# Two layers of parallel retention and mLSTM heads, with separate sample tokens

A Trainium2 kernel in Tile, and a series of changes to it. Each change is traced through the code, then its result is given.

The kernel walks SEQ = 2048 tokens in NTB = 4 blocks of four 128-token chunks, and takes each block through DEPTH = 2 layers in which four retention heads and four mLSTM heads work side by side. TensorE multiplies inputs and weights that are split into high and low float32r parts; the accumulators are PSUM banks that `pt` hands out and `drop` takes back. Python generators (`ret_unit`, `m_unit`, `conv_unit`, `norm_unit` and others) issue the follow-up work on VectorE, ScalarE and GpSimd, and `Sched` models engine times to decide when each generator resumes and which engine `tt` and `cp` pick. The order of data and the semaphores come from the framework. Slot reuse is kept free of deadlock by counters such as `use`, `fly` and `done_with`, which limit how many tiles of a tag are open.

## The inputs

The reference program's inputs, by name, type and shape:

~~~text
x_prompt: float32 [1, 2048, 1024]
x_sample: float32 [8, 1, 1024]
state_ret: float32 [2, 8, 4, 128, 128]
state_mlstm_C: float32 [2, 8, 4, 128, 128]
state_mlstm_n: float32 [2, 8, 4, 128]
state_mlstm_m: float32 [2, 8, 4]
state_conv: float32 [2, 8, 3, 1024]
w_in: float32 [2, 1024, 4616]
conv_w: float32 [2, 4, 1024]
conv_b: float32 [2, 1024]
b_i: float32 [2, 4]
b_f: float32 [2, 4]
g_ret: float32 [2, 512]
g_m: float32 [2, 512]
w_out: float32 [2, 1024, 1024]
ln_g: float32 [2, 1024]
ln_b: float32 [2, 1024]
~~~

## The kernel

This version passes the check below. Parts that the changes do not touch are left out, as marked.

~~~python
from collections import deque
import numpy as np
import concourse.bass as bass
import concourse.tile as tile
from concourse import mybir
F32 = mybir.dt.float32
F32R = mybir.dt.float32r
AF = mybir.ActivationFunctionType
ALU = mybir.AluOpType
PSUM = bass.MemoryType.PSUM
DRAM = bass.MemoryType.DRAM
P = 128
D = 1024
NK = 8
SEQ = 2048
TB = 512
NCB = TB // P
NTB = SEQ // TB
H = 4
HD = 128
NS = 8
DEPTH = 2
ALPHA = float((2 * DEPTH) ** 0.25)
EPS = 1e-5
ORDER = ["R1", "V0", "Q0", "R2", "Q1", "V1", "Q2", "R0", "V2", "Q3", "R3", "V3"]
PAST_LEN = 16384
ISQ = float(HD ** -0.5)
GAM = [1.0 - 2.0 ** (-5.0 - h) for h in range(H)]
NSLOT = 10
NSTAGE = 9
SAMPLE_HEADS = {(0, 0): (0, 3), (1, 0): (1, 2), (1, 1): (0, 3), (2, 1): (1, 2)}
BLOCK = -1.0
SEM = 0.1
LOSLACK = 2.0
LEAD = 4
CUT = 832
LAT = {
    "VV": 0.05, "VA": 0.04, "VP": 0.06, "VG": 0.08, "VD": 0.1, "AV": 0.04, "AA": 0.05, "AP": 0.06, "AG": 0.08, "AD": 0.1,
    "GV": 0.04, "GA": 0.04, "GG": 0.08, "GP": 0.06, "GD": 0.1, "PV": 0.22, "PA": 0.22, "PG": 0.25, "PP": 0.0, "PD": 0.2,
    "DV": 0.05, "DA": 0.05, "DG": 0.08, "DP": 0.06, "DD": 0.05,
}
OVERLAP = dict(V=0.08, A=0.1, G=0.0)
MARGIN = 0.05
LEAST = dict(acc=2, pa=1, pb=1, pc=2)
MOST = dict(acc=3, pa=2, pb=2, pc=4)
class Sched:
    def __init__(self):
        self.t = 0.0
        self.free = dict(V=0.0, A=0.0, G=0.0, D=0.0)
        self.held = dict(V=deque(maxlen=12), G=deque(maxlen=12))
        self.wr = {}
        self.rd = {}
        self.al = {}
        self.keyed = set()
        self.rings = {}
        self.q = []
        self.bg = []
    def key(self, ap):
        name = ap.tensor.name
        return (name, ap.offset) if name in self.keyed else name
    def note_alloc(self, tag, bufs, ap):
        ring = self.rings.setdefault(tag, deque(maxlen=bufs))
        if len(ring) == bufs:
            self.al[ap.tensor.name] = self.idle(ring[0])
        ring.append(ap.tensor.name)
    def idle(self, name):
        return max(self.wr.get(name, (0.0,))[0], self.rd.get(name, 0.0), self.al.get(name, 0.0))
    def seen(self, key, eng):
        t, e = self.wr.get(key, (0.0, eng))
        return t + LAT[e + eng]
    def start(self, eng, out, ins, ready):
        t = ready
        for a in ins:
            t = max(t, self.seen(self.key(a), eng))
        k = self.key(out)
        return max(t, self.seen(k, eng), self.rd.get(k, 0.0), self.al.get(k, 0.0))
    def done(self, eng, out, ins, end):
        self.wr[self.key(out)] = (end, eng)
        for a in ins:
            k = self.key(a)
            self.rd[k] = max(self.rd.get(k, 0.0), end + SEM)
    def port(self, eng, s):
        for a, e in self.held["G" if eng == "V" else "V"]:
            if a <= s < e:
                s = e
        return s
    def op(self, eng, out, ins, dur, lock):
        s = self.start(eng, out, ins, self.free[eng])
        if lock:
            s = self.port(eng, s)
            self.held[eng].append((s, s + dur))
        self.free[eng] = s + dur - OVERLAP[eng]
        self.done(eng, out, ins, s + dur)
    def finish(self, eng, out, ins, dur, lock=False):
        s = self.start(eng, out, ins, self.free[eng])
        return (self.port(eng, s) if lock else s) + dur
    def at(self, *aps):
        t = 0.0
        for a in aps:
            t = max(t, self.seen(self.key(a), "P"))
        return t + MARGIN
    def add(self, gen):
        try:
            d = next(gen)
        except StopIteration:
            return
        self.q.append([d, gen])
    def pump(self):
        for f in self.bg:
# ... lines 110 to 122 left out
    def wait(self, cond):
        n = 0
        while not cond():
            self.t += 0.1
            self.pump()
            n += 1
            assert n < 5000, "schedule does not proceed"
def cols(ap):
    n = 1
    for s in ap.shape[1:]:
        n *= s
    return n
def cost(eng, name, out, ins, power=False):
    n = cols(ins[0]) if name in ("bn_stats", "reduce_sum") else cols(out)
    wide = sum(1 for a in ins if a.space != PSUM and (cols(a) > 1 or cols(out) == 1))
    local = all(a.space != PSUM for a in ins)
    ptr = sum(1 for a in ins[1:] if cols(a) == 1 and n > 1)
    if eng == "V":
        if name == "bn_aggr":
            return 0.18, False
        if name == "tensor_tensor_scan":
            return 0.2 + n / 480.0, False
        if name == "reciprocal":
            return 0.155 + n / 120.0, False
        copy = name == "tensor_copy" and local
        dur = 0.15 + 0.06 * min(ptr, 1) + n / (1920.0 if copy else 960.0)
        return dur, local and (wide > 1 or copy) and n > 1
    if eng == "A":
        base = 0.16 if name == "copy" and not local else 0.19 if name == "copy" else 0.205
        return base + (0.18 if ptr > 1 else 0.09 if ptr else 0.0) + n / 1200.0, False
    if name == "memset":
        return 0.13 + n / 400.0, False
    if name == "tensor_copy":
        return 0.18 + n / 400.0, True
    return (0.55 if power else 0.18 + n / 460.0), True
class Eng:
    def __init__(self, S, eng, kind):
        self.S, self.eng, self.kind = S, eng, kind
    def __getattr__(self, name):
        fn = getattr(self.eng, name)
        def call(*args, **kw):
            aps = [a for a in list(args) + list(kw.values()) if hasattr(a, "tensor")]
            out, ins = aps[0], aps[1:]
            power = self.kind == "G" and "pow" in str(kw.get("op", args[-1]))
            self.S.op(self.kind, out, ins, *cost(self.kind, name, out, ins, power))
            return fn(*args, **kw)
        return call
def build(tc, I, O):
    nc = tc.nc
    S = Sched()
    V, A, G = Eng(S, nc.vector, "V"), Eng(S, nc.scalar, "A"), Eng(S, nc.gpsimd, "G")
    pools = []
    def pool(name, space=None):
        cm = tc.tile_pool(name=name, bufs=1, space=space) if space is not None else tc.tile_pool(name=name, bufs=1)
        pools.append(cm)
        return cm.__enter__()
    sb = pool("sb")
    ps = pool("ps", PSUM)
    dr = pool("dr", DRAM)
    def st(shape, tag, bufs=1, dt=F32):
        t = sb.tile(shape, dt, tag=tag, name=tag, bufs=bufs)
        S.note_alloc(tag, bufs, t)
        return t
    def bank():
        free = [i for i in range(8) if i not in held]
        return min((S.idle(S.rings["bank%d" % i][0]) if "bank%d" % i in S.rings else 0.0, i) for i in free)
    def pt(tag):
        _, i = bank()
        t = ps.tile([P, 512], F32, tag="bank%d" % i, name=tag, bufs=1)
        S.note_alloc("bank%d" % i, 1, t)
        held[i] = t
        use[tag].append(t)
        return t
    use = dict(acc=[], pa=[], pb=[], pc=[], sT=[], kT=[], kk=[], srow=[])
    held = {}
    def full(tag):
        if len(use[tag]) >= MOST[tag]:
            return True
        others = sum(max(0, LEAST[o] - len(use[o])) for o in LEAST if o != tag)
        return 8 - len(held) <= others or bank()[0] > S.t
    def drop(tag, t):
        use[tag].remove(t)
        for i in [i for i in held if held[i] is t]:
            del held[i]
    def ldma(out, in_):
        size = 1
        for d in out.shape:
            size *= d
        s = max(S.free["D"], S.t) + 4.0 * size / 320e3
        S.free["D"] = s
        S.done("D", out, [in_], s + 2.0)
        nc.sync.dma_start(out=out, in_=in_)
    def tt(out, a, b, op, slack=0.0):
        v = S.finish("V", out, [a, b], *cost("V", "tensor_tensor", out, [a, b]))
        g = S.finish("G", out, [a, b], *cost("G", "tensor_tensor", out, [a, b]))
        (V if v + slack <= g else G).tensor_tensor(out, a, b, op)
    def cp(out, a):
        v = S.finish("V", out, [a], *cost("V", "tensor_copy", out, [a]))
        c = S.finish("A", out, [a], *cost("A", "copy", out, [a]))
        if c <= v + 0.2:
            A.copy(out, a)
        else:
            V.tensor_copy(out, a)
    def pe(out, lhsT, rhs, dur):
        ins = [a for a in (lhsT, rhs) if a.tensor.name not in S.keyed]
        k = S.key(out)
        t = max(S.t, S.rd.get(k, 0.0), S.al.get(k, 0.0))
        for a in ins:
            t = max(t, S.seen(S.key(a), "P"))
        S.t = t + dur
        S.done("P", out, ins, S.t)
    def mmr(out, lhsT, rhs, start, stop, beside=False):
        nc.tensor.matmul(out, lhsT=lhsT, rhs=rhs, start=start, stop=stop)
        pe(out, lhsT, rhs, 0.02 if beside else max(cols(rhs) / 2230.0, 0.11 * lhsT.shape[-1] / 128.0))
    def mmf(out, lhsT, rhs, start=True, stop=True, beside=False):
        nc.tensor.matmul(out, lhsT=lhsT, rhs=rhs, start=start, stop=stop)
        dur = max(cols(rhs) / 580.0, 0.26 * lhsT.shape[-1] / 128.0 if cols(rhs) < 16 else 0.22)
        pe(out, lhsT, rhs, 0.02 if beside else dur)
    def tr(out, in_, ident):
        nc.tensor.transpose(out, in_, ident)
        pe(out, in_, ident, 0.11)
# ... lines 244 to 247 left out
    mdec = [consts[:, (3 + h) * P:(4 + h) * P] for h in range(H)]
    vsc = [consts[:, 7 * P + h:7 * P + h + 1] for h in range(H)]
    epr = [consts[:, 7 * P + 4 + h:7 * P + 5 + h] for h in range(H)]
    ones = st([P, 1], "ones")
    mhalf = st([P, 1], "mhalf")
    epsc = st([P, 1], "epsc")
    zr = st([H, P], "zr")
    vones = [st([P, HD + 1], f"m_v{i}") for i in range(6)]
    fly = dict(R=0, M=0, v=0, tok=0, sy=0, lock=0, th=0, op=0)
    bmask = st([72, NS + P], "bmask")
    KR = st([72, P], "KR", dt=F32R)
    VR = st([72, P], "VR", dt=F32R)
# ... lines 260 to 268 left out
    CN = [[st([P, HD + 1], f"C{l}{h}") for h in range(H)] for l in range(DEPTH)]
# ... lines 270 to 272 left out
    x1d = [dr.tile([P, D], F32, tag=f"x1d{c}", name=f"x1d{c}", bufs=1) for c in range(NCB)]
    xs1d = dr.tile([NS, D], F32, tag="xs1d", name="xs1d", bufs=1)
# ... lines 275 to 278 left out
    def grp(key, ap, n, scale=None, ks=range(NK)):
        first.setdefault(key, {})
        if key[1:] not in lows:
            tag = "low%d%s" % key[1:]
            lows[key[1:]] = dr.tile([NK, P, n], F32, tag=tag, name=tag, bufs=1)
        for k in ks:
            first[key][k] = len(jobs)
            jobs.append(("w", ap, k, n, scale, key))
    def xjob(b, c, halves=(0, 1)):
        for s in halves:
            first["x", b, c] = len(jobs)
            jobs.append(("x", I["xT"][b * NCB + c], s, 512, None, (b, c)))
# ... lines 291 to 323 left out
    L = dict(dma=0, split=0, inuse=0, need=0, staged=0)
# ... lines 325 to 330 left out
    def samples_use(key):
        heads = SAMPLE_HEADS.get(key[0:2], ())
        if key[2][0] == "O":
            return len(heads) > 0 and 0 not in heads
        return int(key[2][1]) in heads
    def can_stage(n):
        ring = S.rings.get("stage", ())
        for i in range(n):
            q = L["staged"] + i
            if q >= NSTAGE and (q - NSTAGE not in done_with or S.idle(ring[i]) > S.t):
                return False
        return True
    def stage(src):
        t = st([P, 512], "stage", NSTAGE)
        ldma(out=t[:, 0:src.shape[-1]], in_=src)
        L["staged"] += 1
        return t, L["staged"] - 1
# ... lines 348 to 363 left out
    def split_x(j):
        _, ap, k, n, _, (b, c) = jobs[j]
        if b > 0 and not phases[b - 1, DEPTH - 1]["o1"][c]:
            return
        [(t, q)] = stg.pop(j)
        t = t.rearrange("p (k t) -> p k t", t=P)
        hi = xh[:, 4 * k:4 * k + 4, c * P:(c + 1) * P]
        lo = xl[:, 4 * k:4 * k + 4, c * P:(c + 1) * P]
        cp(hi, t)
        L["split"] += 1
        def low():
            tt(lo, t, hi.bitcast(F32), ALU.subtract)
            done_with.add(q)
            phases[b, 0][("x", "xb")[k], c] = S.at(hi, lo)
        late.append((S.at(hi) - 0.1, low))
    def split_w(j):
        _, ap, k, n, sc, key = jobs[j]
# ... lines 381 to 383 left out
        w = (st([P, 512], "wh", NSLOT, F32R), st([P, 512], "wl", NSLOT, F32R))
        hi, lo = w[0][:, 0:n], w[1][:, 0:n]
        urgent = j < L["need"] + 5
        g = None if sc is None else gout[sc][:, k:k + 1]
        if sc is not None:
            A.activation(hi, t[:, 0:n], AF.Identity, scale=g)
        elif urgent:
            cp(hi, t[:, 0:n])
        else:
            A.copy(hi, t[:, 0:n])
        L["split"] += 1
        L["inuse"] += 1
        if rest:
            (tl, ql), = rest
            if j not in raw:
                done_with.add(q)
            def low():
                cp(lo, tl[:, 0:n])
                done_with.add(ql)
                wslot[j] = (hi, lo)
            late.append((S.at(tl), low))
            return
        def low():
            if sc is None:
                tt(lo, t[:, 0:n], hi.bitcast(F32), ALU.subtract, 0.0 if urgent else LOSLACK)
            else:
                V.scalar_tensor_tensor(lo, t[:, 0:n], g, hi.bitcast(F32), ALU.mult, ALU.subtract)
            if j not in raw:
                done_with.add(q)
            wslot[j] = (hi, lo)
            keep.append((S.at(lo), lows[key[1:]][k], lo.bitcast(F32)))
        late.append((S.at(hi) - 0.1, low))
    def loader():
        load()
        if keep and keep[0][0] <= S.t:
            _, dst, src = keep.popleft()
            ldma(out=dst, in_=src)
        if late and late[0][0] <= S.t:
            late.popleft()[1]()
        j = L["split"]
        if j >= L["dma"] or len(late) > 3 or S.t < S.at(stg[j][0][0]) or not (S.free["A"] <= S.t + 0.5 or j < L["need"] + 5):
            return
        (split_x if jobs[j][0] == "x" else split_w)(j)
    S.bg.append(loader)
    def until(t):
        while S.t < t:
            S.t = min(t, S.t + 0.1)
            S.pump()
    def slot(key, k):
        j = L["need"] = first[key][k]
        S.wait(lambda: j in wslot)
        return wslot[j]
    def free_slot(key, k):
        j = first[key][k]
        del wslot[j]
        freed.add(j)
        L["inuse"] -= 1
    def mmw(out, lhsT, rhs, w, start, stop):
        until(S.at(w))
        mmr(out, lhsT, rhs, start, stop)
        S.pump()
    def acc_tile():
        S.wait(lambda: not full("acc"))
        return pt("acc")
# ... lines 448 to 462 left out
    def accum_w(key, out, c0, last):
        for k in range(NK):
            hi, lo = slot(key, k)
            mmw(out, hi[:, c0:c0 + P], xh[:, k, :], hi, k == 0, False)
            mmw(out, hi[:, c0:c0 + P], xl[:, k, :], hi, False, False)
            mmw(out, lo[:, c0:c0 + P], xh[:, k, :], lo, False, k == NK - 1)
            if last:
                free_slot(key, k)
            yield k
    def accum_q(key, out, t0, n):
        ph = phases[key[0:2]]
        if key[1:] == (0, ORDER[0]):
            for c in range(t0 // P, (t0 + n) // P):
                S.wait(lambda: ("xb", c) in ph)
                until(ph["xb", c])
        for k in range(NK):
            hi, lo = slot(key, k)
            mmw(out, hi[:, 384:512], xh[:, k, t0:t0 + n], hi, k == 0, False)
            mmw(out, hi[:, 384:512], xl[:, k, t0:t0 + n], hi, False, False)
            mmw(out, lo[:, 384:512], xh[:, k, t0:t0 + n], lo, False, k == NK - 1)
            yield k
# ... lines 484 to 498 left out
    def alone(part):
        make, end = part
        a = make()
        for _ in a[1]:
            pass
        end(a[0])
    def s_rows(key, n):
# ... lines 506 to 511 left out
        for r in range(2):
            group = js[4 * r:4 * r + 4]
            while (any(j not in raw or S.at(raw[j][0]) > S.t for j in group)
                   or r == 0 and (L["split"] <= js[2] or full("pc") or len(use["srow"]) >= 2 or flag not in sp)):
                yield BLOCK
            if r == 0:
                pc = pt("pc")
                rows = st([NS, 512], "srow", 2)
                use["srow"].append(rows)
            for i, j in enumerate(group):
                t, q = raw.pop(j)
                mmf(pc[32 * i:32 * i + NS, 0:n], src[:, 4 * r + i, :], t[:, 0:n], r == 0, r == 1, i > 0)
                if j in wslot or j in freed or key[0] > 0 and j < L["split"]:
                    done_with.add(q)
        yield S.t
        A.copy(rows[:, 0:n], pc[96:96 + NS, 0:n])
        yield S.at(rows)
        for i in (2, 1, 0):
            V.tensor_tensor(rows[:, 0:n], pc[32 * i:32 * i + NS, 0:n], rows[:, 0:n], ALU.add)
        drop("pc", pc)
        S.add(dict(R=s_ret, Q=s_conv, V=s_ml, O=s_out)[g[0]](sp, h, rows))
    def q_unit(ph, h, acc, t0, n):
        rq = ph["rq"].get(h)
        if rq is None:
            rq = ph["rq"][h] = st([P, TB], "r_q", 2)
        sl = slice(t0, t0 + n)
        cos, sin = ph["ropeT"][:, 0, sl], ph["ropeT"][:, 1, sl]
        while fly["th"]:
            yield BLOCK
        fly["th"] = 1
        t = st([P, TB], "c_th", 1)[:, 0:n]
        V.tensor_tensor(rq[:, sl], acc[:, 0:n], cos, ALU.mult)
        V.tensor_tensor(t[0:64], acc[64:128, 0:n], sin[64:128], ALU.mult)
        V.tensor_tensor(t[64:128], acc[0:64, 0:n], sin[0:64], ALU.mult)
        drop("acc", acc)
        yield S.at(t) - 0.3
        tt(rq[:, sl], rq[:, sl], t, ALU.add)
        fly["th"] = 0
        for c in range(t0 // P, (t0 + n) // P):
            ph["rq"][h, c] = rq[:, c * P:(c + 1) * P]
    def ret_unit(ph, h, c, acc):
        b, l = ph["b"], ph["l"]
        cos = ph["rope"][:, 0, c, :]
        sin = ph["rope"][:, 1, c, :]
        fly["R"] += 1
        e = st([P, 384], "r_e", 2)
        cp(e, acc[:, 0:384])
        drop("acc", acc)
        yield S.at(e)
        rot = st([P, P], "r_rot", 4)
        t2 = st([P, P], "r_t2", 2)
        V.scalar_tensor_tensor(t2[:, 0:64], e[:, 64:128], -1.0, sin, ALU.mult, ALU.mult)
        tt(t2[:, 64:128], e[:, 0:64], sin, ALU.mult)
        tt(rot.rearrange("p (a d) -> p a d", a=2), e[:, 0:P].rearrange("p (a d) -> p a d", a=2),
           cos.unsqueeze(1).to_broadcast([P, 2, 64]), ALU.mult)
        gate = st([P, HD], "r_g", 4)
        A.activation(gate, e[:, 256:384], AF.Tanh, scale=0.5)
        vv = st([P, HD], "r_v", 4)
        A.mul(vv, e[:, 128:256], vsc[h])
        yield min(S.at(rot, t2), S.t + 0.6)
        tt(rot, rot, t2, ALU.add)
        V.scalar_tensor_tensor(gate, gate, 1.0, e[:, 256:384], ALU.add, ALU.mult)
        yield S.at(rot)
        while full("pa") or len(use["kT"]) >= 2:
            yield BLOCK
        pa = pt("pa")
        tr(pa[:, 0:P], rot, ident)
        kT = st([P, P], "r_kT", 2)
        use["kT"].append(kT)
        cp(kT, pa[:, 0:P])
        yield S.at(kT)
        while len(use["sT"]) >= 3 or (h, c) not in ph["rq"] or S.at(ph["rq"][h, c]) > S.t:
            yield BLOCK
        qT = ph["rq"][h, c]
        mmf(pa[:, 256:384], kT, qT)
        drop("kT", kT)
        sT = st([P, P], "sT", 3)
        use["sT"].append(sT)
        V.tensor_tensor(sT, pa[:, 256:384], mdec[h], ALU.mult)
        drop("pa", pa)
        yield S.at(sT, vv)
        start = b == 0 and c == 0
        Sx = Sret[l][h]
        while full("pb") or ph["rs"][h] != c or (not start and S.at(Sx) > S.t):
            yield BLOCK
        pb = pt("pb")
        mmf(pb[:, 256:384], rot, vv)
        mmf(pb[:, 0:P], sT, vv, True, start)
        if not start:
            mmf(pb[:, 0:P], qT, Sx, False, True)
        drop("sT", sT)
        stt = st([P, 6], "bst", 3)
        mv = st([P, 2], "bmv", 3)
        fac = st([P, 1], "fac", 3)
        V.bn_stats(stt, pb[:, 0:P])
        V.bn_aggr(mv, stt)
        if start:
            V.tensor_copy(Sx, pb[:, 256:384])
        else:
            V.scalar_tensor_tensor(Sx, Sx, float(GAM[h] ** P), pb[:, 256:384], ALU.mult, ALU.add)
        ph["rs"][h] = c + 1
        if (b, c) == (NTB - 1, NCB - 1):
            ldma(out=O["ret_p"][l, h], in_=Sx)
        yield S.at(mv)
        G.tensor_tensor(fac, mv[:, 1:2], epr[h], ALU.add)
        G.tensor_tensor(fac, fac, mhalf, ALU.pow)
        yield S.at(fac)
        A.mul(gate, gate, fac)
        yield S.at(gate)
        V.scalar_tensor_tensor(ph["y"][c][:, h * HD:(h + 1) * HD], pb[:, 0:P], mv[:, 0:1], gate,
                               ALU.subtract, ALU.mult)
        drop("pb", pb)
        ph["yr"][c] += 1
        fly["R"] -= 1
    def conv_unit(ph, h, which, acc):
        b, l = ph["b"], ph["l"]
        U = st([P, TB + 3], "c_U", 2)
        hl = halo[l][:, h, which, :]
        cp(U[:, 3:TB + 3], acc)
        drop("acc", acc)
        if b == 0:
            G.memset(U[:, 0:3], 0.0)
# ... lines 634 to 642 left out
        a = st([P, TB], "c_q" if which == 0 else "c_k", 1)
        A.activation(a, U[:, 3:TB + 3], AF.Identity, bias=cw[:, 4:5], scale=cw[:, 3:4])
        for j in range(3):
            yield S.at(a) - 0.3
# ... lines 647 to 651 left out
        th = st([P, TB], "c_th", 1)
        A.activation(th, a, AF.Tanh, scale=0.5)
        yield S.at(th) - 0.2
        V.scalar_tensor_tensor(a, th, 1.0, a, ALU.add, ALU.mult)
# ... lines 656 to 671 left out
    def rows_unit(ph, h):
        while not ph["gates"] or h > 0 and ph["ms"][h - 1] < NCB:
            yield BLOCK
        qt = st([P, TB], "c_qt", 1)
        arg = st([P, TB], "c_arg", 1)
        for t, src in ((qt, ph["wid"]), (arg, ph["Md"])):
            ldma(out=t, in_=src[h:h + 1, :].to_broadcast([P, TB]))
        ph["rows"][h] = (qt, arg)
    def log_sigmoid(out, f, shape, tag):
        def tmp(i):
            return st(shape, f"{tag}{i}", 1)
# ... lines 683 to 695 left out
    def gates_unit(ph):
# ... lines 697 to 727 left out
        for c in range(NCB):
            sl = slice(c * P, (c + 1) * P)
            V.tensor_tensor_scan(Mr[:, sl], zr, pc[0:H, sl], mp[:, c:c + 1], ALU.add, ALU.max)
            dst = mp[:, c + 1:c + 2] if c + 1 < NCB else mcar[l]
            V.tensor_tensor(dst, Mr[:, (c + 1) * P - 1:(c + 1) * P], bL[:, c:c + 1], ALU.add)
        drop("pc", pc)
        yield S.at(Mr, mp)
        ph["Md"] = dr.tile([H, TB], F32, tag="Md", name="Md", bufs=2)
# ... lines 736 to 742 left out
        for c in range(NCB):
            sl = slice(c * P, (c + 1) * P)
            A.activation(wi[:, sl], Mr[:, sl], AF.Exp, bias=mp[:, c:c + 1], scale=-1.0)
        emt = st([P, NCB, H], "g_emt", 2)
        V.tensor_tensor(emt, pc[:, 0:nn].rearrange("p (c h) -> p c h", h=H), bcol, ALU.add)
        drop("pc", pc)
        yield S.at(wi, emt)
        A.activation(emt, emt, AF.Exp, scale=-1.0)
        ph["wid"] = dr.tile([H, TB], F32, tag="wid", name="wid", bufs=2)
        ldma(out=ph["wid"], in_=wi)
        ph["emt"] = emt
        yield S.at(ph["wid"], ph["Md"], emt)
        ph["gates"] = True
        if b == NTB - 1:
            ldma(out=O["m_p"][l], in_=mcar[l])
    def m_unit(ph, h, c, acc):
        b, l = ph["b"], ph["l"]
        w0 = 264 if h == 0 else 256
        fly["M"] += 1
        e = st([P, 264], "m_e", 2)
        v1 = vones[fly["v"] % 6]
        fly["v"] += 1
        A.copy(e[:, 0:w0], acc[:, 0:w0])
        A.copy(v1[:, 0:HD], acc[:, w0:w0 + HD])
        drop("acc", acc)
        yield S.at(e)
        gt = st([P, 256], "m_t", 2)
        A.activation(gt, e[:, 0:256], AF.Tanh, scale=0.5)
        if h == 0:
            V.tensor_tensor(ph["G"][:, c, :], e[:, 256:264], gb[l], ALU.add)
            if c == NCB - 1:
                S.add(gates_unit(ph))
        yield S.at(gt)
        gate = st([P, HD], "m_g", 6)
        V.scalar_tensor_tensor(gate, gt[:, P:2 * P], 1.0, e[:, P:2 * P], ALU.add, ALU.mult)
        V.scalar_tensor_tensor(gate, gt[:, 0:P], 1.0, gate, ALU.add, ALU.mult)
        while h not in ph["mh"] or full("pa") or len(use["sT"]) >= 3 or len(use["kk"]) >= 2:
            yield BLOCK
        qp, kp, qt, wc, arg = ph["mh"][h]
        sl = slice(c * P, (c + 1) * P)
        W = st([P, P], "m_W", 2)
        A.activation(W, arg[:, sl], AF.Exp, bias=ph["u"][:, c, h:h + 1])
        pa = pt("pa")
        tr(pa[:, 0:P], kp[:, sl], ident)
        mmf(pa[:, P:2 * P], kp[:, sl], qp[:, sl])
        sT = st([P, P], "sT", 3)
        use["sT"].append(sT)
        kk = st([P, P], "m_kk", 2)
        use["kk"].append(kk)
        yield S.at(W)
        V.scalar_tensor_tensor(sT, pa[:, P:2 * P], 0.25 * ISQ, W, ALU.mult, ALU.mult)
        V.tensor_scalar(kk, pa[:, 0:P], W[:, P - 1:P], 0.25 * ISQ, ALU.mult, ALU.mult)
        drop("pa", pa)
        yield S.at(sT, kk)
        start = b == 0 and c == 0
        C = CN[l][h]
        while full("pb") or ph["ms"][h] != c or (not start and S.at(C) > S.t):
            yield BLOCK
        pb = pt("pb")
        mmf(pb[:, 256:256 + HD + 1], kk, v1)
        mmf(pb[:, 0:HD + 1], sT, v1, True, start)
        if not start:
            mmf(pb[:, 0:HD + 1], qt[:, sl], C, False, True)
        drop("kk", kk)
        drop("sT", sT)
        stt = st([P, 6], "bst", 3)
        mv = st([P, 2], "bmv", 3)
        fac = st([P, 1], "fac", 3)
        rd = st([P, 1], "rd", 3)
        V.bn_stats(stt, pb[:, 0:HD])
        V.scalar_tensor_tensor(rd, pb[:, HD:HD + 1], -1.0, ph["emt"][:, c, h:h + 1], ALU.mult, ALU.max)
        V.tensor_tensor(rd, rd, pb[:, HD:HD + 1], ALU.max)
        V.bn_aggr(mv, stt)
        V.reciprocal(rd, rd)
        V.tensor_scalar(fac, mv[:, 1:2], rd, rd, ALU.mult, ALU.mult)
        if start:
            V.tensor_copy(C, pb[:, 256:256 + HD + 1])
        else:
            V.scalar_tensor_tensor(C, C, wc[:, c:c + 1], pb[:, 256:256 + HD + 1], ALU.mult, ALU.add)
        ph["ms"][h] = c + 1
        if (b, c) == (NTB - 1, NCB - 1):
            V.tensor_scalar(C, C, 2.0, None, ALU.mult)
            ldma(out=O["CN_p"][l, h], in_=C)
        yield S.at(fac)
        G.tensor_tensor(fac, fac, epsc, ALU.add)
        G.tensor_tensor(fac, fac, mhalf, ALU.pow)
        G.tensor_tensor(fac, fac, rd, ALU.mult)
        yield S.at(fac)
        A.mul(gate, gate, fac)
        yield S.at(gate)
        V.scalar_tensor_tensor(ph["y"][c][:, (H + h) * HD:(H + h + 1) * HD], pb[:, 0:HD], mv[:, 0:1], gate,
                               ALU.subtract, ALU.mult)
        drop("pb", pb)
        ph["ym"][c] += 1
        fly["M"] -= 1
    def to_operand(src, c, flag, scope, ready=None):
        done = []
        while ready is None and fly["op"]:
            yield BLOCK
        fly["op"] += ready is None
        for s in range(2):
            while full("pc") or (ready is not None and not ready(s)) or S.at(src) > S.t:
                yield BLOCK
            pc = pt("pc")
            for k in range(4):
                kk = 4 * s + k
                tr(pc[:, k * P:(k + 1) * P], src[:, kk * P:(kk + 1) * P], ident)
            hi = xh[:, 4 * s:4 * s + 4, c * P:(c + 1) * P]
            lo = xl[:, 4 * s:4 * s + 4, c * P:(c + 1) * P]
            pv = pc.rearrange("p (k t) -> p k t", t=P)
            cp(hi, pv)
            done.append((hi, lo, pv, pc))
            if ready is not None or s == 1:
                yield S.at(hi) - 0.1
                for hi, lo, pv, pc in done:
                    V.tensor_tensor(lo, pv, hi.bitcast(F32), ALU.subtract)
                    drop("pc", pc)
                if s == 0:
                    done = []
            else:
                yield S.t + 0.2
        fly["op"] -= ready is None
        scope[flag] = S.at(*[d[1] for d in done])
    def wait_x(ph, c):
        if ("x", ph["b"], c) in first and ph["l"] == 0:
            L["need"] = first["x", ph["b"], c]
        S.wait(lambda: ("x", c) in ph)
        until(ph["x", c])
    def norm_unit(ph, c, nxt):
        b, l = ph["b"], ph["l"]
        r, bst = ph["r"][c], ph["bst"][c]
        mv = st([P, 2], "l_mv", 2)
        fac = st([P, 2], "l_fac", 2)
        last = (b, l) == (NTB - 1, DEPTH - 1)
        fast = (b, l) == (NTB - 1, DEPTH - 1)
        cut = CUT if last else 832
        lnt = ph["ln"]
        V.bn_aggr(mv, bst if last and c == NCB - 1 else bst[:, 0:2, :])
        if fast:
            V.scalar_tensor_tensor(r[:, 0:cut], r[:, 0:cut], mv[:, 0:1], lnt[:, 0, 0:cut], ALU.subtract, ALU.mult)
        yield S.at(mv) - 0.1
        G.tensor_tensor(fac[:, 0:1], mv[:, 1:2], epsc, ALU.add)
        G.tensor_tensor(fac[:, 0:1], fac[:, 0:1], mhalf, ALU.pow)
        yield S.at(fac) - 0.1
        V.scalar_tensor_tensor(fac[:, 1:2], mv[:, 0:1], -1.0, fac[:, 0:1], ALU.mult, ALU.mult)
        yield S.at(fac) - 0.2
        dst = O["y"][(b * NCB + c) * P:(b * NCB + c + 1) * P, :] if l == DEPTH - 1 else x1d[c]
        if fast:
            A.activation(r[:, cut:D], r[:, cut:D], AF.Identity, bias=fac[:, 1:2], scale=fac[:, 0:1])
            V.scalar_tensor_tensor(r[:, 0:cut], r[:, 0:cut], fac[:, 0:1], lnt[:, 1, 0:cut], ALU.mult, ALU.add)
            G.tensor_tensor(r[:, cut:D], r[:, cut:D], lnt[:, 0, cut:D], ALU.mult)
            if last:
                ldma(out=dst[:, 0:cut], in_=r[:, 0:cut])
            G.tensor_tensor(r[:, cut:D], r[:, cut:D], lnt[:, 1, cut:D], ALU.add)
            if last:
                ldma(out=dst[:, cut:D], in_=r[:, cut:D])
        else:
            for s in range(2):
                q = slice(512 * s, 512 * s + 512)
                A.activation(r[:, q], r[:, q], AF.Identity, bias=fac[:, 1:2], scale=fac[:, 0:1])
            for w, op in ((0, ALU.mult), (1, ALU.add)):
                yield S.at(r) - 0.6
                for s in range(2):
                    q = slice(512 * s, 512 * s + 512)
                    while l == DEPTH - 1 and min(S.free["V"], S.free["G"] + 0.6) > S.t + 0.3:
                        yield BLOCK
                    tt(r[:, q], r[:, q], lnt[:, w, q], op)
        yield S.at(r)
        if not last:
            ldma(out=dst, in_=r)
        if l < DEPTH - 1:
            for d in to_operand(r, c, ("x", c), nxt):
                yield d
        fly["tok"] -= 1
    def s_norm(pb, y, gate, epst, rd=None):
        stt = st([NS, 6], "s_st", 1)
        mv = st([NS, 2], "s_mv", 1)
# ... lines 920 to 931 left out
        V.scalar_tensor_tensor(y, pb, mv[:, 0:1], gate, ALU.subtract, ALU.mult)
    def s_attn(qrow, qT, St, o, scale):
        while full("pc") or S.at(St) > S.t:
            yield BLOCK
# ... lines 936 to 948 left out
    def s_pair(krow, vrow):
        A.copy(KR[0:NS, :], krow)
        A.copy(VR[0:NS, :], vrow)
        A.copy(KR[32:32 + NS, :], krow)
        A.copy(VR[64:64 + NS, :], vrow)
        yield S.at(KR, VR) - 0.1
        V.tensor_tensor(KR[64:64 + NS, :], krow, KR[0:NS, :].bitcast(F32), ALU.subtract)
        V.tensor_tensor(VR[32:32 + NS, :], vrow, VR[0:NS, :].bitcast(F32), ALU.subtract)
    def s_outer(half):
        Vm = st([72, 4, HD], "s_Vm", 1, F32R)
        tt(Vm, VR.bitcast(F32).unsqueeze(1).to_broadcast([72, 4, HD]),
           bmask[:, 4 * half:4 * half + 4].unsqueeze(2).to_broadcast([72, 4, HD]), ALU.mult)
        yield S.at(Vm)
        while full("pc"):
            yield BLOCK
        pc = pt("pc")
        mmr(pc, KR, Vm.rearrange("p b e -> p (b e)"), True, True)
        drop("pc", pc)
        yield pc
    def s_lock(ph):
        while fly["lock"]:
            yield BLOCK
        fly["lock"] = 1
        if "ys" not in ph:
            while fly["sy"]:
                yield BLOCK
            ph["ys"] = st([NS, D], "s_y", 1)
# ... lines 976 to 1064 left out
    def s_gates(ph, rows):
# ... lines 1066 to 1070 left out
        W = st([NS, 4, H], "s_W", 1)
# ... lines 1072 to 1185 left out
    def s_final(ph, r, nxt):
        l = ph["l"]
        bst = st([NS, 2, 6], "s_st2", 1)
        mv = st([NS, 2], "s_mv", 1)
        fac = st([NS, 1], "s_fac", 1)
        for s in range(2):
            V.bn_stats(bst[:, s, :], r[:, 512 * s:512 * s + 512])
        V.bn_aggr(mv, bst)
        G.tensor_tensor(fac, mv[:, 1:2], epsc[0:NS, :], ALU.add)
        G.tensor_tensor(fac, fac, mhalf[0:NS, :], ALU.pow)
        V.tensor_scalar(r, r, mv[:, 0:1], fac, ALU.subtract, ALU.mult)
        V.tensor_tensor(r, r, ph["ln"][0:NS, 0, :], ALU.mult)
        V.tensor_tensor(r, r, ph["ln"][0:NS, 1, :], ALU.add)
# ... lines 1199 to 1206 left out
        fly["sy"] = 0
    phases = {}
    for b in range(NTB):
        for l in range(DEPTH):
            phases[b, l] = dict(b=b, l=l, gates=False, qk={}, rq={}, mh={}, rows={}, rs=[0] * H, ms=[0] * H, yr=[0] * NCB, ym=[0] * NCB, xf=[False] * NCB, o1=[False] * NCB,
                                y={}, r={}, bst={})
    samples = [dict(l=l, sqk={}, sW=None, sd=0) for l in range(DEPTH)]
    ropes = {}
    def phase(b, l):
        ph = phases[b, l]
        nxt = phases.get((b, l + 1) if l + 1 < DEPTH else (b + 1, 0))
        sp = samples[l]
        heads = SAMPLE_HEADS.get((b, l), ())
        last_heads = len(heads) > 0 and 0 not in heads
        ph["rope"], ph["ropeT"] = ropes[b]
        ph["G"] = st([P, NCB, 8], "g_G", 1)
        for c in range(NCB):
            ph["y"][c] = None
        if 0 in heads:
            def sbuf_unit():
                while L["dma"] < 2 * NK:
                    yield BLOCK
                sp["sbuf"] = st([P, H, 2, 3, NS], "s_buf", 1)
                ldma(out=sp["sbuf"], in_=I["sbufT"][l])
                for j in range(2):
                    ldma(out=O["conv_s"][l, :, :, j, :], in_=I["sbuf"][l, :, :, j + 1, :])
            S.add(sbuf_unit())
        if last_heads:
            def ysg():
                while sp["sd"] < 2 * H:
                    yield BLOCK
                for d in s_operand(sp["ys"], sp, "yst"):
                    yield d
            S.add(ysg())
        def yt(c):
            def ready(half):
                return ph["xf"][c] and (ph["yr"] if half == 0 else ph["ym"])[c] == H
            yield S.t
            for d in to_operand(ph["y"][c], c, ("yt", c), ph, ready):
                yield d
            r = st([P, D], "tok", NCB)
            ldma(out=r, in_=I["x"][(b * NCB + c) * P:(b * NCB + c + 1) * P, :] if l == 0 else x1d[c])
            ph["r"][c] = r
            ph["bst"][c] = st([P, 4, 6], "l_bst", NCB)
        for g in ORDER:
# ... lines 1252 to 1259 left out
                def part(w):
                    def make():
                        acc = acc_tile()
                        return acc, accum_w(key, acc, w * P, w == 1)
                    return make, lambda acc: S.add(conv_unit(ph, h, w, acc))
# ... lines 1265 to 1268 left out
            def part(c):
                def make():
                    wait_x(ph, c)
                    acc = acc_tile()
                    return acc, accum(key, acc[:, 0:n], c, n, c == NCB - 1)
                def end(acc):
                    if ph["y"][c] is None:
                        S.wait(lambda: fly["tok"] < NCB)
                        fly["tok"] += 1
                        ph["y"][c] = st([P, D], "tok", NCB)
                    ph["xf"][c] = g == ORDER[-1]
                    if g[0] == "R":
                        S.wait(lambda: fly["R"] < 4)
                        S.add(ret_unit(ph, h, c, acc))
                    else:
                        S.wait(lambda: fly["M"] < 6)
                        S.add(m_unit(ph, h, c, acc))
                return make, end
            def qpart(t0, tn):
                def make():
                    for c in range(t0 // P, (t0 + tn) // P):
                        wait_x(ph, c)
                    acc = acc_tile()
                    return acc, accum_q(key, acc[:, 0:tn], t0, tn)
                return make, lambda acc: S.add(q_unit(ph, h, acc, t0, tn))
# ... lines 1294 to 1397 left out
    def table(pos):
        ang = (pos.astype(np.float32)[:, None] * inv[None, :]).astype(np.float64)
        return np.stack([np.cos(ang), np.sin(ang)]).astype(np.float32)
# ... lines 1401 to 1410 left out
def layouts(a):
    W = H * HD
# ... lines 1413 to 1417 left out
    def cols(i):
        return w[..., i * W:(i + 1) * W].reshape(DEPTH, P, NK, H, HD)
    def heads(ids):
        return np.concatenate([cols(i) for i in ids], axis=-1).transpose(0, 3, 1, 2, 4)
# ... lines 1422 to 1440 left out
OUTS = dict(
# ... lines 1442 to 1445 left out
def kernel(**inputs):
# ... lines 1447 to 1452 left out
    for name, arr in host.items():
        arr = np.ascontiguousarray(arr)
        arrays[f"in_{name}"] = arr
        I[name] = nc.dram_tensor(f"in_{name}", arr.shape, mybir.dt.from_np(arr.dtype), kind="ExternalInput").ap()
    for name, shape in OUTS.items():
        O[name] = nc.dram_tensor(f"out_{name}", shape, F32, kind="ExternalOutput").ap()
# ... lines 1459 to 1474 left out
~~~

## The check

Each version is built for the chip and then run in the instruction-level simulator with its race detector on. The run must end, and the outputs must be finite and agree with the reference within bounds. A version can fail by a data race (a PSUM bank conflict among them), a semaphore race, a deadlock, NaN or inf, wrong values, a read of memory that it has not written, or a refusal by the build. The simulator fills memory that was never written with NaN and refuses most reads of bytes that still belong to an earlier tile. Tile gives a tile its slot at its first write; tiles of one tag take their slots in the order in which the code first writes them, while other ready work may be reordered; a deadlock over slots is found when the kernel is built.

## Change 1, to the kernel above

~~~diff
--- before.py
+++ after.py
@@ -811,10 +811,10 @@
         rd = st([P, 1], "rd", 3)
         V.bn_stats(stt, pb[:, 0:HD])
         V.scalar_tensor_tensor(rd, pb[:, HD:HD + 1], -1.0, ph["emt"][:, c, h:h + 1], ALU.mult, ALU.max)
-        V.tensor_tensor(rd, rd, pb[:, HD:HD + 1], ALU.max)
+        V.scalar_tensor_tensor(rd, rd, 1e18, pb[:, HD:HD + 1], ALU.min, ALU.max)
         V.bn_aggr(mv, stt)
-        V.reciprocal(rd, rd)
-        V.tensor_scalar(fac, mv[:, 1:2], rd, rd, ALU.mult, ALU.mult)
+        V.scalar_tensor_tensor(rd, rd, EPS, rd, ALU.mult, ALU.mult)
+        V.tensor_tensor(fac, mv[:, 1:2], rd, ALU.add)
         if start:
             V.tensor_copy(C, pb[:, 256:256 + HD + 1])
         else:
@@ -824,9 +824,7 @@
             V.tensor_scalar(C, C, 2.0, None, ALU.mult)
             ldma(out=O["CN_p"][l, h], in_=C)
         yield S.at(fac)
-        G.tensor_tensor(fac, fac, epsc, ALU.add)
         G.tensor_tensor(fac, fac, mhalf, ALU.pow)
-        G.tensor_tensor(fac, fac, rd, ALU.mult)
         yield S.at(fac)
         A.mul(gate, gate, fac)
         yield S.at(gate)
~~~

The change folds the denominator into the variance in `m_unit`, replacing the reciprocal and two GpSimd steps with an `EPS`-scaled square of `rd`, added before the power and preceded by a `1e18` cap. Two things are to be checked: whether `fac` still equals the former normaliser for every `rd`, and whether the square stays finite when `emt` is huge, given where the cap sits relative to `pb[:, HD:HD + 1]`.

With s for `pb[:, HD:HD + 1]`, the earlier lines form d = max(|s|, `emt`), take 1/d, and end with (var/d² + EPS)^-0.5 · 1/d. Moving 1/d under the root gives (var + EPS·d²)^-0.5. The new lines compute that: `V.scalar_tensor_tensor(rd, rd, EPS, rd, ALU.mult, ALU.mult)` gives EPS·d², `V.tensor_tensor(fac, mv[:, 1:2], rd, ALU.add)` adds the variance, and the remaining `ALU.pow` takes the root. Up to d = 1e18, and short of a d so tiny that d² underflows or 1/d² overflows, the two forms differ only by rounding.

`emt` comes from `AF.Exp` and can be infinite. `ALU.min` with 1e18 is the first operation, so it caps max(-s, `emt`) before `ALU.max` with s. The square is then (1e18 · 1e-5) · 1e18 = 1e31, below fp32's 3.4e38. Beyond the cap `fac` is about 3e-16, where the former value was at most that, so the row is zero beside the outputs either way.

A positive s is uncapped, and EPS·s² overflows only past about 5.8e21. It comes from the same matmuls as the columns that `bn_stats` already squares. The new instruction that reads `pb` has one PSUM input, and `drop("pb", pb)` still follows the last read.

Verdict: it passes the check.

Result: the version passed the check.

## Change 2, on top of change 1

This one passes the check and is taken as given; later changes start from it.

~~~diff
--- before.py
+++ after.py
@@ -193,7 +193,7 @@
         held[i] = t
         use[tag].append(t)
         return t
-    use = dict(acc=[], pa=[], pb=[], pc=[], sT=[], kT=[], kk=[], srow=[])
+    use = dict(acc=[], pa=[], pb=[], pc=[], sT=[], kT=[], kk=[], srow=[], t2=[], gt=[])
     held = {}
     def full(tag):
         if len(use[tag]) >= MOST[tag]:
@@ -552,25 +552,28 @@
     def ret_unit(ph, h, c, acc):
         b, l = ph["b"], ph["l"]
         cos = ph["rope"][:, 0, c, :]
-        sin = ph["rope"][:, 1, c, :]
         fly["R"] += 1
-        e = st([P, 384], "r_e", 2)
-        cp(e, acc[:, 0:384])
-        drop("acc", acc)
-        yield S.at(e)
+        while "sins" not in ph or len(use["t2"]) >= 2:
+            yield BLOCK
+        sin = ph["sins"][:, :, c, :]
+        gate = st([P, HD], "r_g", 4)
+        vv = st([P, HD], "r_v", 4)
         rot = st([P, P], "r_rot", 4)
         t2 = st([P, P], "r_t2", 2)
-        V.scalar_tensor_tensor(t2[:, 0:64], e[:, 64:128], -1.0, sin, ALU.mult, ALU.mult)
-        tt(t2[:, 64:128], e[:, 0:64], sin, ALU.mult)
-        tt(rot.rearrange("p (a d) -> p a d", a=2), e[:, 0:P].rearrange("p (a d) -> p a d", a=2),
-           cos.unsqueeze(1).to_broadcast([P, 2, 64]), ALU.mult)
-        gate = st([P, HD], "r_g", 4)
-        A.activation(gate, e[:, 256:384], AF.Tanh, scale=0.5)
-        vv = st([P, HD], "r_v", 4)
-        A.mul(vv, e[:, 128:256], vsc[h])
-        yield min(S.at(rot, t2), S.t + 0.6)
+        use["t2"].append(t2)
+        rv = rot.rearrange("p (a d) -> p a d", a=2)
+        tv = t2.rearrange("p (a d) -> p a d", a=2)
+        kv = acc[:, 0:P].rearrange("p (a d) -> p a d", a=2)
+        A.mul(vv, acc[:, 128:256], vsc[h])
+        A.activation(gate, acc[:, 256:384], AF.Tanh, scale=0.5)
+        yield S.at(gate) - 0.2
+        V.scalar_tensor_tensor(gate, gate, 1.0, acc[:, 256:384], ALU.add, ALU.mult)
+        V.tensor_tensor(rv, kv, cos.unsqueeze(1).to_broadcast([P, 2, 64]), ALU.mult)
+        V.tensor_tensor(tv, kv[:, ::-1, :], sin, ALU.mult)
+        drop("acc", acc)
+        yield S.at(rot, t2) - 0.1
         tt(rot, rot, t2, ALU.add)
-        V.scalar_tensor_tensor(gate, gate, 1.0, e[:, 256:384], ALU.add, ALU.mult)
+        drop("t2", t2)
         yield S.at(rot)
         while full("pa") or len(use["kT"]) >= 2:
             yield BLOCK
@@ -613,7 +616,7 @@
         if (b, c) == (NTB - 1, NCB - 1):
             ldma(out=O["ret_p"][l, h], in_=Sx)
         yield S.at(mv)
-        G.tensor_tensor(fac, mv[:, 1:2], epr[h], ALU.add)
+        tt(fac, mv[:, 1:2], epr[h], ALU.add)
         G.tensor_tensor(fac, fac, mhalf, ALU.pow)
         yield S.at(fac)
         A.mul(gate, gate, fac)
@@ -869,8 +872,8 @@
     def norm_unit(ph, c, nxt):
         b, l = ph["b"], ph["l"]
         r, bst = ph["r"][c], ph["bst"][c]
-        mv = st([P, 2], "l_mv", 2)
-        fac = st([P, 2], "l_fac", 2)
+        mv = st([P, 2], "l_mv", NCB)
+        fac = st([P, 2], "l_fac", NCB)
         last = (b, l) == (NTB - 1, DEPTH - 1)
         fast = (b, l) == (NTB - 1, DEPTH - 1)
         cut = CUT if last else 832
@@ -1217,6 +1220,16 @@
         heads = SAMPLE_HEADS.get((b, l), ())
         last_heads = len(heads) > 0 and 0 not in heads
         ph["rope"], ph["ropeT"] = ropes[b]
+        if l == 0:
+            def sins_unit():
+                while S.key(ph["rope"]) not in S.wr or S.at(ph["rope"]) > S.t:
+                    yield BLOCK
+                sins = st([P, 2, NCB, 64], "sins", 1)
+                V.tensor_scalar(sins[:, 0], ph["rope"][:, 1], -1.0, None, ALU.mult)
+                A.copy(sins[:, 1], ph["rope"][:, 1])
+                for d in range(DEPTH):
+                    phases[b, d]["sins"] = sins
+            S.add(sins_unit())
         ph["G"] = st([P, NCB, 8], "g_G", 1)
         for c in range(NCB):
             ph["y"][c] = None
~~~

## Change 3, on top of change 2

~~~diff
--- before.py
+++ after.py
@@ -27,7 +27,7 @@
 ISQ = float(HD ** -0.5)
 GAM = [1.0 - 2.0 ** (-5.0 - h) for h in range(H)]
 NSLOT = 10
-NSTAGE = 9
+NSTAGE = 10
 SAMPLE_HEADS = {(0, 0): (0, 3), (1, 0): (1, 2), (1, 1): (0, 3), (2, 1): (1, 2)}
 BLOCK = -1.0
 SEM = 0.1
@@ -41,13 +41,14 @@
 }
 OVERLAP = dict(V=0.08, A=0.1, G=0.0)
 MARGIN = 0.05
+GLATE = 0.3
 LEAST = dict(acc=2, pa=1, pb=1, pc=2)
 MOST = dict(acc=3, pa=2, pb=2, pc=4)
 class Sched:
     def __init__(self):
         self.t = 0.0
         self.free = dict(V=0.0, A=0.0, G=0.0, D=0.0)
-        self.held = dict(V=deque(maxlen=12), G=deque(maxlen=12))
+        self.book = dict(V=deque(maxlen=16), G=deque(maxlen=16))
         self.wr = {}
         self.rd = {}
         self.al = {}
@@ -80,15 +81,33 @@
             k = self.key(a)
             self.rd[k] = max(self.rd.get(k, 0.0), end + SEM)
     def port(self, eng, s):
-        for a, e in self.held["G" if eng == "V" else "V"]:
-            if a <= s < e:
-                s = e
+        for b in self.book["G" if eng == "V" else "V"]:
+            if b[2] and b[0] <= s < b[1]:
+                s = b[1]
         return s
+    def push(self, eng, s, end):
+        late = [b for b in self.book[eng] if b[2] and s < b[0] < end]
+        if not late:
+            return
+        first = min(b[0] for b in late)
+        d = end - first
+        for b in self.book[eng]:
+            if b[0] >= first:
+                k = b[3]
+                if self.wr.get(k) == (b[1], eng):
+                    self.wr[k] = (b[1] + d, eng)
+                b[0] += d
+                b[1] += d
+                for k in b[4]:
+                    self.rd[k] = max(self.rd.get(k, 0.0), b[1] + SEM)
+        self.free[eng] += d
     def op(self, eng, out, ins, dur, lock):
         s = self.start(eng, out, ins, self.free[eng])
         if lock:
             s = self.port(eng, s)
-            self.held[eng].append((s, s + dur))
+            self.push("G" if eng == "V" else "V", s, s + dur)
+        if eng in self.book:
+            self.book[eng].append([s, s + dur, lock, self.key(out), [self.key(a) for a in ins]])
         self.free[eng] = s + dur - OVERLAP[eng]
         self.done(eng, out, ins, s + dur)
     def finish(self, eng, out, ins, dur, lock=False):
@@ -215,7 +234,7 @@
     def tt(out, a, b, op, slack=0.0):
         v = S.finish("V", out, [a, b], *cost("V", "tensor_tensor", out, [a, b]))
         g = S.finish("G", out, [a, b], *cost("G", "tensor_tensor", out, [a, b]))
-        (V if v + slack <= g else G).tensor_tensor(out, a, b, op)
+        (V if v + slack <= g + GLATE else G).tensor_tensor(out, a, b, op)
     def cp(out, a):
         v = S.finish("V", out, [a], *cost("V", "tensor_copy", out, [a]))
         c = S.finish("A", out, [a], *cost("A", "copy", out, [a]))
@@ -762,23 +781,25 @@
         b, l = ph["b"], ph["l"]
         w0 = 264 if h == 0 else 256
         fly["M"] += 1
-        e = st([P, 264], "m_e", 2)
+        while len(use["gt"]) >= 2:
+            yield BLOCK
         v1 = vones[fly["v"] % 6]
         fly["v"] += 1
-        A.copy(e[:, 0:w0], acc[:, 0:w0])
+        gt = st([P, 256], "m_t", 2)
+        use["gt"].append(gt)
         A.copy(v1[:, 0:HD], acc[:, w0:w0 + HD])
-        drop("acc", acc)
-        yield S.at(e)
-        gt = st([P, 256], "m_t", 2)
-        A.activation(gt, e[:, 0:256], AF.Tanh, scale=0.5)
+        A.activation(gt, acc[:, 0:256], AF.Tanh, scale=0.5)
+        yield S.at(gt) - 0.2
+        gate = st([P, HD], "m_g", 6)
+        V.scalar_tensor_tensor(gate, gt[:, P:2 * P], 1.0, acc[:, P:2 * P], ALU.add, ALU.mult)
         if h == 0:
-            V.tensor_tensor(ph["G"][:, c, :], e[:, 256:264], gb[l], ALU.add)
+            V.tensor_tensor(ph["G"][:, c, :], acc[:, 256:264], gb[l], ALU.add)
             if c == NCB - 1:
                 S.add(gates_unit(ph))
-        yield S.at(gt)
-        gate = st([P, HD], "m_g", 6)
-        V.scalar_tensor_tensor(gate, gt[:, P:2 * P], 1.0, e[:, P:2 * P], ALU.add, ALU.mult)
+        drop("acc", acc)
+        yield S.at(gate) - 0.2
         V.scalar_tensor_tensor(gate, gt[:, 0:P], 1.0, gate, ALU.add, ALU.mult)
+        drop("gt", gt)
         while h not in ph["mh"] or full("pa") or len(use["sT"]) >= 3 or len(use["kk"]) >= 2:
             yield BLOCK
         qp, kp, qt, wc, arg = ph["mh"][h]
@@ -872,8 +893,8 @@
     def norm_unit(ph, c, nxt):
         b, l = ph["b"], ph["l"]
         r, bst = ph["r"][c], ph["bst"][c]
-        mv = st([P, 2], "l_mv", NCB)
-        fac = st([P, 2], "l_fac", NCB)
+        mv = st([P, 2], "l_mv", 2)
+        fac = st([P, 2], "l_fac", 2)
         last = (b, l) == (NTB - 1, DEPTH - 1)
         fast = (b, l) == (NTB - 1, DEPTH - 1)
         cut = CUT if last else 832
~~~

The change models port delays with `book` and `push`, biases `tt` toward VectorE, adds a `stage` slot, lets `m_unit` read `acc` directly, and returns `l_mv` and `l_fac` to two slots. Two things are to be checked: whether `acc` and `m_t` are dropped only after their last reads are issued, and whether at most two `norm_unit` generators ever need live `mv` and `fac` tiles.

`acc` is read by the `A.copy` into `v1`, the `A.activation` into `gt`, the first `gate` instruction and, for h == 0, the write of `ph["G"]`; `drop("acc", acc)` stands after all four. `gt` is read by both `gate` instructions and dropped after the second, and `len(use["gt"]) >= 2` matches the two `m_t` slots. The first place holds.

In `norm_unit`, `V.bn_aggr` first writes `mv`. Its last common read, `V.scalar_tensor_tensor(fac[:, 1:2], mv[:, 0:1], ...)`, is issued two yields later. No `use` list covers `l_mv`; the only bound printed is `fly["tok"] < NCB`, which admits four units. `push` adds delay to `free["V"]` and `GLATE` moves work to VectorE, so `S.at(mv)` lies further ahead and units stay parked longer.

A third unit's `bn_aggr` can then be issued while two units are parked, with 2 of 2 slots held. It waits for a slot; each slot waits for a parked unit's `scalar_tensor_tensor`; those stand behind it on VectorE, which `tc.manual_schedule()` keeps in the written order. The circle is closed. Staged tiles whose readers stand behind it on VectorE are not released, so the ten `stage` slots fill up too. `l_fac`, also cut to two, is first written later, so `l_mv` stops first.

Verdict: it deadlocks.

Result: the version deadlocked.

~~~text
DeadlockException: Deadlock detected!
Tile l_mv_23669 (needed by I-23671, InstBNStatsAggregate from kernel.py::187) is waiting for a slot of tag 'l_mv' (without tag= or offset=, a tile's tag is its name) of pool 'sb' (bufs=2); all of that tag's slots are held by l_mv_23585, l_mv_23624.
Tile stage_23728 (needed by I-23729, InstDMACopy from kernel.py::233) is waiting for a slot of tag 'stage' (without tag= or offset=, a tile's tag is its name) of pool 'sb' (bufs=10); all of that tag's slots are held by stage_23598, stage_23631, stage_23662, stage_23664, stage_23691, stage_23693, stage_23702, stage_23708, stage_23720, stage_23725.
If the tiles on a line above must be live at the same time, raise bufs= for their tag or give some of them another tag.
  line 1491, in kernel: with tile.TileContext(nc) as tc:
~~~

## Change 4, on top of change 2

~~~diff
--- before.py
+++ after.py
@@ -41,13 +41,14 @@
 }
 OVERLAP = dict(V=0.08, A=0.1, G=0.0)
 MARGIN = 0.05
+GLATE = 0.3
 LEAST = dict(acc=2, pa=1, pb=1, pc=2)
 MOST = dict(acc=3, pa=2, pb=2, pc=4)
 class Sched:
     def __init__(self):
         self.t = 0.0
         self.free = dict(V=0.0, A=0.0, G=0.0, D=0.0)
-        self.held = dict(V=deque(maxlen=12), G=deque(maxlen=12))
+        self.book = dict(V=deque(maxlen=16), G=deque(maxlen=16))
         self.wr = {}
         self.rd = {}
         self.al = {}
@@ -80,15 +81,33 @@
             k = self.key(a)
             self.rd[k] = max(self.rd.get(k, 0.0), end + SEM)
     def port(self, eng, s):
-        for a, e in self.held["G" if eng == "V" else "V"]:
-            if a <= s < e:
-                s = e
+        for b in self.book["G" if eng == "V" else "V"]:
+            if b[2] and b[0] <= s < b[1]:
+                s = b[1]
         return s
+    def push(self, eng, s, end):
+        late = [b for b in self.book[eng] if b[2] and s < b[0] < end]
+        if not late:
+            return
+        first = min(b[0] for b in late)
+        d = end - first
+        for b in self.book[eng]:
+            if b[0] >= first:
+                k = b[3]
+                if self.wr.get(k) == (b[1], eng):
+                    self.wr[k] = (b[1] + d, eng)
+                b[0] += d
+                b[1] += d
+                for k in b[4]:
+                    self.rd[k] = max(self.rd.get(k, 0.0), b[1] + SEM)
+        self.free[eng] += d
     def op(self, eng, out, ins, dur, lock):
         s = self.start(eng, out, ins, self.free[eng])
         if lock:
             s = self.port(eng, s)
-            self.held[eng].append((s, s + dur))
+            self.push("G" if eng == "V" else "V", s, s + dur)
+        if eng in self.book:
+            self.book[eng].append([s, s + dur, lock, self.key(out), [self.key(a) for a in ins]])
         self.free[eng] = s + dur - OVERLAP[eng]
         self.done(eng, out, ins, s + dur)
     def finish(self, eng, out, ins, dur, lock=False):
@@ -215,7 +234,7 @@
     def tt(out, a, b, op, slack=0.0):
         v = S.finish("V", out, [a, b], *cost("V", "tensor_tensor", out, [a, b]))
         g = S.finish("G", out, [a, b], *cost("G", "tensor_tensor", out, [a, b]))
-        (V if v + slack <= g else G).tensor_tensor(out, a, b, op)
+        (V if v + slack <= g + GLATE else G).tensor_tensor(out, a, b, op)
     def cp(out, a):
         v = S.finish("V", out, [a], *cost("V", "tensor_copy", out, [a]))
         c = S.finish("A", out, [a], *cost("A", "copy", out, [a]))
@@ -762,23 +781,25 @@
         b, l = ph["b"], ph["l"]
         w0 = 264 if h == 0 else 256
         fly["M"] += 1
-        e = st([P, 264], "m_e", 2)
+        while len(use["gt"]) >= 2:
+            yield BLOCK
         v1 = vones[fly["v"] % 6]
         fly["v"] += 1
-        A.copy(e[:, 0:w0], acc[:, 0:w0])
+        gt = st([P, 256], "m_t", 2)
+        use["gt"].append(gt)
         A.copy(v1[:, 0:HD], acc[:, w0:w0 + HD])
-        drop("acc", acc)
-        yield S.at(e)
-        gt = st([P, 256], "m_t", 2)
-        A.activation(gt, e[:, 0:256], AF.Tanh, scale=0.5)
+        A.activation(gt, acc[:, 0:256], AF.Tanh, scale=0.5)
+        yield S.at(gt) - 0.2
+        gate = st([P, HD], "m_g", 6)
+        V.scalar_tensor_tensor(gate, gt[:, P:2 * P], 1.0, acc[:, P:2 * P], ALU.add, ALU.mult)
         if h == 0:
-            V.tensor_tensor(ph["G"][:, c, :], e[:, 256:264], gb[l], ALU.add)
+            V.tensor_tensor(ph["G"][:, c, :], acc[:, 256:264], gb[l], ALU.add)
             if c == NCB - 1:
                 S.add(gates_unit(ph))
-        yield S.at(gt)
-        gate = st([P, HD], "m_g", 6)
-        V.scalar_tensor_tensor(gate, gt[:, P:2 * P], 1.0, e[:, P:2 * P], ALU.add, ALU.mult)
+        drop("acc", acc)
+        yield S.at(gate) - 0.2
         V.scalar_tensor_tensor(gate, gt[:, 0:P], 1.0, gate, ALU.add, ALU.mult)
+        drop("gt", gt)
         while h not in ph["mh"] or full("pa") or len(use["sT"]) >= 3 or len(use["kk"]) >= 2:
             yield BLOCK
         qp, kp, qt, wc, arg = ph["mh"][h]
~~~

The change replaces `held` with a `book` that `push` can shift, adds `GLATE` to the choice in `tt`, and lets `m_unit` read `acc` directly under a `gt` limit. Two things are to be checked: whether the shifted times leave an issue order in which no tile's slot is claimed before its earlier holder's last read, and whether an `m_unit` waiting on `use["gt"]` while holding `acc` always resumes.

`push` changes only entries of `book`, `wr`, `rd` and `free`. These steer `S.at`, the choices in `tt` and `cp`, and `bank`. The claims on slots named below are limited by counters that move when instructions are issued. In `m_unit` and `ret_unit` a PSUM bank stays in `held` until `drop`, which follows its last read. `bst`, `bmv`, `fac` and `rd` have 3 slots and live inside a `pb`, of which `MOST` allows 2. `r_rot`, `r_g` and `r_v` have 4 slots under `fly["R"] < 4`, and `m_g` has 6 under `fly["M"] < 6`.

`norm_unit` has no `use` list, but `fly["tok"]` rises under `fly["tok"] < NCB` and falls only at the unit's end. At most 4 units are open for the 4 slots each of `l_mv` and `l_fac`, however late `S.at(mv)` falls.

A holder of `gt` passes two yields before `drop("gt", gt)`: `S.at(gt) - 0.2` and `S.at(gate) - 0.2`. Both are times, with no `BLOCK` and no bank to obtain between them, and `S.wait` advances `S.t` and pumps. Each holder thus reaches its drop, so a waiting `m_unit` resumes and frees its `acc`.

Verdict: it passes the check.

Result: the version passed the check.
